# Two-layer post-norm network of gated FFNs, differential attention, pooling and recurrence

A Trainium2 kernel in raw Bass, and a series of changes to it. Each change is traced through the code, then its result is given.

The kernel runs the six phases of `ORDER` on 256 tokens, held in `x_tok` as two tiles of 128. The sync engine loads weight units into `raw`; the scalar engine copies each into `w_hi` as float32r, the vector engine writes the remainder to `w_lo`, and the tensor engine forms each product with these units in three matmuls. In an FFN phase the hidden chunks pass through `G`, are transposed through `T[0]`, are split into `hT_hi` and `hT_lo`, and are accumulated into the PSUM banks of `Y`. The vector engine then adds the residual and normalises, with `rstd` computed on GpSimd. Counting semaphores such as `hidT_lo`, `y_done`, `var_ready`, `rstd_ready` and `x_ready` order the engines, and the sync engine stores the last phase's columns as `x_ready` rises.

## The inputs

The reference program's inputs, by name, type and shape:

~~~text
x: float32 [1, 256, 1024]
positions: int32 [1, 256]
ln_gain: float32 [2, 3, 1024]
ln_bias: float32 [2, 3, 1024]
ffn1_w_in: float32 [2, 1024, 5632]
ffn1_w_out: float32 [2, 2816, 1024]
ffn2_w_in: float32 [2, 1024, 5632]
ffn2_w_out: float32 [2, 2816, 1024]
ab_w_in: float32 [1, 1024, 2048]
ab_w_o: float32 [1, 1024, 1024]
diff_lambda: float32 [1, 4, 64]
diff_subln: float32 [1, 128]
pool_w: float32 [1, 4, 128, 128]
pool_scale: float32 [1, 512]
c_w_in: float32 [1, 1024, 4096]
c_w_o: float32 [1, 1024, 1024]
c_norm: float32 [1, 128]
hgrn_gamma: float32 [2, 1024]
~~~

## The kernel

This version passes the check below. Parts that the changes do not touch are left out, as marked.

~~~python
from contextlib import ExitStack
import concourse.bass as bass
from concourse import mybir
ALU = mybir.AluOpType
ACT = mybir.ActivationFunctionType
AX = mybir.AxisListType
F32 = mybir.dt.float32
F32R = mybir.dt.float32r
I32 = mybir.dt.int32
U8 = mybir.dt.uint8
P = 128
D = 1024
SEQ = 256
TT = SEQ // P
KB = D // P
D_FF = 2816
FC = 256
NC = D_FF // FC
NPAIR = (NC - 3) // 2
NH = NC + 1
HEADS_A = 4
POOLS = (2, 4, 8, 16)
UNIT = 2048
RAW = 3
RING = 6
LEVELS = (64, 32, 16, 8, 4, 2, 1)
NL = len(LEVELS)
N_DECAY = NL + 2
DEPTH = 2
ALPHA = (2 * DEPTH) ** 0.25
LN_EPS = 1e-5
LAMBDA_INIT = 0.2
SM_SCALE = 64 ** -0.5
TWO_PI_1, TWO_PI_2, TWO_PI_3 = 6.28125, 0.0019350051879882812, 3.019916050561733e-07
ROUND = 1.5 * 2.0 ** 23
NEG = -1e30
C_ID = 0
C_CAUSAL = C_ID + P
C_INVF = C_CAUSAL + P
C_BAND = C_INVF + 32
C_DECAY = C_BAND + 4 * 3 * P
C_MASK = C_DECAY + N_DECAY * P
C_END = C_MASK + NL * P
ORDER = ("F0", "AB", "F1", "F2", "C", "F3")
def build(nc, x, positions, ln_gain, ln_bias, ffn1_w_in, ffn1_w_out, ffn2_w_in, ffn2_w_out, ab_w_in, ab_w_o,
          diff_lambda, diff_subln, pool_w, pool_scale, c_w_in, c_w_o, c_norm, hgrn_gamma, consts, out):
    with ExitStack() as ctx:
        def sb(name, shape, dt=F32):
            return ctx.enter_context(nc.sbuf_tensor(name, shape, dt))
        def sem(name):
            return ctx.enter_context(nc.semaphore(name))
        raw = sb("raw", [P, RAW, UNIT])
        w_hi = sb("w_hi", [P, RING, UNIT], F32R)
        w_lo = sb("w_lo", [P, RING, UNIT], F32R)
        x_tok = sb("x_tok", [P, TT, D])
        xT_hi = sb("xT_hi", [P, KB, SEQ], F32R)
        xT_lo = sb("xT_lo", [P, KB, SEQ], F32R)
        hT_hi = sb("hT_hi", [P, 2, 512], F32R)
        hT_lo = sb("hT_lo", [P, 2, 512], F32R)
        ffn_tok = sb("ffn_tok", [P, 2, TT, FC])
        ln_gb = sb("ln_gb", [P, 2, D])
        arena = sb("arena", [P, 8704])
        decay = sb("decay", [P, N_DECAY, P], F32R)
        level_mask = sb("level_mask", [P, NL, P], U8)
        ident = sb("ident", [P, P])
        causal = sb("causal", [P, P])
        stats = sb("stats", [P, TT, 2, 6])
        mv = sb("mv", [P, TT, 2])
        veps = sb("veps", [P, TT])
        rstd = sb("rstd", [P, TT])
        mhalf = sb("mhalf", [P, 8])
        cols = sb("cols", [P, 8])
        lam = sb("lam", [P, 8])
        sm_max = sb("sm_max", [P, TT, 2, 2])
        sm_sum = sb("sm_sum", [P, TT, 2, HEADS_A])
        sm_fac = sb("sm_fac", [P, TT, 4])
        eps_sum = sb("eps_sum", [P, TT, HEADS_A])
        pos_f = sb("pos_f", [P, TT])
        ssq = sb("ssq", [P, 2, 8])
        kq_own = sb("kq_own", [P, 2, TT, 2])
        pos_i = sb("pos_i", [P, TT], I32)
        psum = ctx.enter_context(nc.psum_tensor("psum", [P, 8, 512], F32))
        bank = [psum[:, i] for i in (0, 1, 4, 5, 2, 3, 6, 7)]
        pair = [psum[:, 2 * i:2 * i + 2] for i in (0, 2, 1, 3)]
        Y = [bank[0:2], bank[2:4]]
        G = bank[4:6]
        T = bank[6:8]
# ... lines 88 to 92 left out
        silu_ready, hid_ready, hidT_done, hidT_hi, hidT_lo = (
            sem("silu_ready"), sem("hid_ready"), sem("hidT_done"), sem("hidT_hi_ready"), sem("hidT_lo_ready"))
        y_done, var_ready, rstd_ready, x_ready = sem("y_done"), sem("var_ready"), sem("rstd_ready"), sem("x_ready")
        xT_done, xT_hi_ready, xT_lo_ready = sem("xT_done"), sem("xT_hi_ready"), sem("xT_lo_ready")
        dve_step, act_step, pool_step = sem("dve_step"), sem("act_step"), sem("pool_step")
        out_stored = sem("out_stored")
        S = {n: sem(n) for n in (
# ... lines 100 to 109 left out
        FFN_UNITS = 3 * NC
        AB_CHUNKS = (0, 1, 2, 3)
        OUT_UNITS = {"AB": (2, 3, 0, 1), "C": (0, 1, 2, 3)}
        GROUPS = 4
        SLOTS = [((0, 0), (1, 0), (0, 1), (1, 1))] + [((0, 0), (0, 1), (1, 0), (1, 1))] * (GROUPS - 1)
        C_CHUNKS = tuple((g, j) for g in range(GROUPS) for j in range(2))
# ... lines 116 to 121 left out
        N_UNITS = at
        AHEAD = 3
        FFN = {"F0": (0, ffn1_w_in, ffn1_w_out), "F1": (0, ffn2_w_in, ffn2_w_out),
               "F2": (1, ffn1_w_in, ffn1_w_out), "F3": (1, ffn2_w_in, ffn2_w_out)}
        NORMS = {"F0": (0, 0.5 / ALPHA), "AB": (1, 1.0 / ALPHA), "F1": (2, 0.5 / ALPHA),
                 "F2": (3, 0.5 / ALPHA), "C": (4, 1.0 / ALPHA), "F3": (5, 0.5 / ALPHA)}
        SILUS = {"F0": 0, "F1": 1, "F2": 2, "F3": 3}
        BEFORE_C = "F2" if "C" in ORDER else None
        BEFORE_AB = "F0" if "AB" in ORDER else None
# ... lines 131 to 151 left out
        def region(a, *shape):
# ... lines 153 to 160 left out
            return v
        def columns(parts):
            w = D // parts
            return [slice(i * w, (i + 1) * w) for i in range(parts)]
        def tile_half(a, t):
            return a.rearrange("p (j t f) -> p j t f", j=2, t=TT)[:, :, t]
# ... lines 167 to 205 left out
        LV = [pair[1], pair[3]]
        Y_MIX = {"AB": [bank[4:6], bank[0:2]], "C": [bank[4:6], bank[2:4]]}
        @block.sync
        def _(sp):
            def load_gate_up(n, n_static, w, kh, c):
                load_halves(n, n_static, w, kh, 2, 0, c)
            def load_halves(n, n_static, w, kh, parts, g0, c):
                if not (type(n) is int and n < RAW):
                    sp.wait_ge(lo_ready, n - RAW + 1)
# ... lines 215 to 224 left out
            for name in ORDER:
                s0 = phases[name]
                if name in FFN:
# ... lines 228 to 231 left out
                    if s0 == 0:
                        sp.dma_start(x_tok[:, 1], x[0, P:2 * P]).then_inc(x_landed[1], 16)
                    for kh in range(2):
                        load_gate_up(s0 + 2 + kh, s0 + 2 + kh, wi, kh, 1)
# ... lines 236 to 267 left out
            for t, parts in ((0, 2), (1, 4)):
                for cs in columns(parts):
                    scaled += 1
                    sp.wait_ge(x_ready, scaled)
                    sp.dma_start(out[0, t * P:(t + 1) * P, cs], x_tok[:, t, cs]).then_inc(out_stored, 16)
            sp.wait_ge(out_stored, 16 * 6)
        @block.scalar
        def _(act):
            steps = [0]
            def step(ins):
                steps[0] += 1
                ins.then_inc(act_step, 1)
                act.wait_ge(act_step, steps[0])
            def split_hi(n, i=None):
# ... lines 282 to 284 left out
                if i is None:
                    act.wait_ge(raw_landed[slot], 32 * (use + 1))
                    if n >= RING:
                        used, value, _ = used_by[n - RING]
                        act.wait_ge(used, value)
                else:
                    used, value, per_iteration = used_by[n - RING]
                    act.wait_ge(raw_landed[slot], i * (32 * RING // RAW) + 32 * (use + 1))
                    act.wait_ge(used, i * per_iteration + value)
                nc.scalar.copy(w_hi[:, n % RING], raw[:, slot]).then_inc(hi_ready, 1)
            def xT_split(m, t):
                for h in range(2):
# ... lines 297 to 299 left out
            def ffn_silu(name, t, c, g):
                act.wait_ge(chunk_done[t], c + (CHUNKS_BEFORE[name] + 1))
                nc.scalar.activation(ffn_tok[:, 0, t], g[:, 0:FC], ACT.Silu).then_inc(silu_ready, 1)
            def ffn_hidT(name, c, par):
                act.wait_ge(hidT_done, c + (SILUS[name] * NH + 1))
                nc.scalar.copy(hT_hi[:, par], T[0]).then_inc(hidT_hi, 1)
            def ffn(name, m):
                s0, hid = phases[name], 2 * SILUS[name] * NC
                if m:
                    xT_split(m, 0)
                split_hi(s0 + 3)
                ffn_silu(name, 0, 0, G[0])
                xT_split(m, 1)
                act.wait_ge(hid_ready, hid + 1)
                ffn_silu(name, 0, 1, G[1])
                split_hi(s0 + 4)
                ffn_silu(name, 1, 0, G[0])
                split_hi(s0 + 5)
                ffn_hidT(name, 0, 0)
                act.wait_ge(hid_ready, hid + 3)
                ffn_silu(name, 1, 1, G[1])
                split_hi(s0 + 6)
                split_hi(s0 + 7)
                ffn_hidT(name, 1, 1)
                if name == BEFORE_AB:
                    act.wait_ge(S["angles_ready"], 1)
                    nc.scalar.activation(sincos, ang[:, 4:6].rearrange("p a (t f) -> p a t f", t=TT), ACT.Sin
                                         ).then_inc(S["sincos_ready"], 1)
                    act.wait_ge(S["lambda_products"], 1)
                    nc.scalar.activation(lam[:, 2:4], lam[:, 0:2], ACT.Exp).then_inc(S["lambda_exps"], 1)
                if name == "F1" and BEFORE_C:
                    act.wait_ge(S["bound_args"], 1)
                    nc.scalar.activation(gam, gam, ACT.Exp).then_inc(S["bound_exps"], 1)
                with act.Fori(0, NPAIR) as i:
                    for par in range(2):
                        n, c = s0 + 8 + 3 * par, i * 2 + (2 + par)
                        for t in range(TT):
                            split_hi(n + t, i)
                            ffn_silu(name, t, c, G[t])
                        split_hi(n + 2, i)
                        ffn_hidT(name, c, par)
                n, c = s0 + FFN_UNITS - 1, NC - 1
                split_hi(n)
                split_hi(n + 1)
                for t in range(TT):
                    ffn_silu(name, t, c, G[t])
                    if t == 0:
                        split_hi(n + 2)
                    act.wait_ge(hidT_done, c + t + (SILUS[name] * NH + 1))
                    nc.scalar.copy(tile_half(hT_hi[:, 0], t), tile_half(T[0], t)).then_inc(hidT_hi, 1)
                    if t == 0:
                        split_hi(n + 3)
            def mix_ab(m):
                s0 = phases["AB"]
                k = CHUNKS_BEFORE["AB"]
                xT_split(m, 0)
                split_hi(s0 + AHEAD)
                xT_split(m, 1)
                for n in range(1, 4):
                    split_hi(s0 + AHEAD + n)
                split_hi(s0 + AHEAD + 4)
                act.wait_ge(chunk_done[0], k + 3)
                nc.scalar.copy(v_tok[:, 0], G[0]).then_inc(S["v_ready"], 1)
                for i in range(4):
                    act.wait_ge(S["qkT_done"], i + 1)
                    nc.scalar.activation((qT, kT)[i // 2][:, :, (i % 2) * P:(i % 2 + 1) * P],
                                         bank[i].rearrange("p (h f) -> p h f", h=4), ACT.Copy,
                                         scale=(SM_SCALE, 1.0)[i // 2]).then_inc(S["qkT_ready"], 1)
                split_hi(s0 + AHEAD + 5)
                act.wait_ge(chunk_done[1], k + 3)
                nc.scalar.copy(v_tok[:, 1], G[1]).then_inc(S["v_ready"], 1)
                exps(0)
                exps(1)
                wT_copy(0)
                split_hi(s0 + AHEAD + 6)
                u_copy(0)
                exps(2)
                wT_copy(1)
                split_hi(s0 + AHEAD + 7)
                u_copy(1)
                for b in range(2):
                    act.wait_ge(S["dT_done"], b + 1)
                    nc.scalar.copy(dT[:, 2 * b:2 * b + 2], bank[4 + b].rearrange("p (g f) -> p g f", g=2)
                                   ).then_inc(S["dT_ready"], 1)
                exps(3)
                wT_copy(2)
                act.wait_ge(S["pool_tables_landed"], 16 * 4)
                for g in range(4):
                    act.wait_ge(S["poolT_done"], g // 2 + 1)
                    nc.scalar.activation(xT_hi[:, 4 + g], bank[4 + g // 2][:, (g % 2) * SEQ:(g % 2 + 1) * SEQ],
                                         ACT.Copy, scale=cols[:, 2 + g:3 + g]).then_inc(S["poolT_hi"], 1)
                squares(0)
                wT_copy(3)
                split_hi(s0 + AHEAD + 8)
                split_hi(s0 + AHEAD + 9)
                squares(1)
                split_hi(s0 + AHEAD + 10)
                for t in range(TT):
                    act.wait_ge(S["oT_done"], t + 1)
                    nc.scalar.activation(xT_hi[:, 0:4, t * P:(t + 1) * P],
                                         bank[2 + t].rearrange("p (h f) -> p h f", h=4),
                                         ACT.Copy, scale=cols[:, 0:1]).then_inc(S["oT_hi"], 1)
                split_hi(s0 + AHEAD + 11)
# ... lines 403 to 413 left out
            def u_copy(t):
                act.wait_ge(chunk_done[t], CHUNKS_BEFORE["AB"] + 4)
                nc.scalar.copy(u_tok[:, t], G[t]).then_inc(S["u_ready"], 1)
# ... lines 417 to 429 left out
            def mix_c(m):
# ... lines 431 to 433 left out
                for g in range(GROUPS):
                    par = g % 2
                    for slot, (j, t) in enumerate(SLOTS[g]):
# ... lines 437 to 450 left out
                        else:
                            if g == 0:
                                act.wait_ge(S["bound_ready"], 1)
                            if g >= 2:
                                act.wait_ge(S["head_ready"], 4 * (g - 1))
                            nc.scalar.copy(val[:, par, t], src[:, 0:256]).then_inc(S["val_ready"], 1)
                            nc.scalar.activation(gate[:, par, t], src[:, 256:512], ACT.Sigmoid
                                                 ).then_inc(S["gate_sigmoid"], 1)
# ... lines 459 to 490 left out
            def log_decay(g):
# ... lines 492 to 494 left out
                if g >= 2:
                    act.wait_ge(S["exponents_done"], 4 * (g - 1))
                nc.scalar.copy(hT_hi[:, par].rearrange("p (t f) -> p t f", t=TT), logf).then_inc(S["logf_hi"], 1)
            def head_kqT(hd):
                act.wait_ge(S["kqT_done"], hd + 1)
# ... lines 500 to 525 left out
            act.dma_start(ident[:], consts[:, C_ID:C_ID + P]).then_inc(const_landed, 16)
            act.dma_start(x_tok[:, 0], x[0, 0:P]).then_inc(x_landed[0], 16)
            split_hi(0)
            xT_split(0, 0)
            split_hi(1)
            split_hi(2)
            for m, name in enumerate(ORDER):
                if name == "AB":
                    mix_ab(m)
# ... lines 535 to 539 left out
        def _(dve):
            steps = [0]
            def step(ins):
                steps[0] += 1
                ins.then_inc(dve_step, 1)
                dve.wait_ge(dve_step, steps[0])
            def split_lo(n, i=None):
                if n >= N_UNITS:
                    return
                dve.wait_ge(hi_ready, n + 1 if i is None else i * RING + (n + 1))
                nc.vector.tensor_tensor(w_lo[:, n % RING], raw[:, n % RAW], w_hi[:, n % RING].bitcast(F32),
                                        ALU.subtract).then_inc(lo_ready, 1)
            def xT_split(m, t):
                for h in range(2):
                    dve.wait_ge(xT_hi_ready, 4 * m + 2 * t + h + 1)
                    dst = (slice(None), slice(4 * h, 4 * h + 4), slice(t * P, (t + 1) * P))
                    nc.vector.tensor_tensor(xT_lo[dst], T[h].rearrange("p (k f) -> p k f", k=4),
                                            xT_hi[dst].bitcast(F32), ALU.subtract).then_inc(xT_lo_ready, 1)
            def norm_stats(name, t):
                n, factor = NORMS[name]
                y = Y if name in FFN else Y_MIX[name]
                for h in range(2):
                    dve.wait_ge(y_done, 4 * n + 2 * t + h + 1)
                    xs = x_tok[:, t, h * 512:(h + 1) * 512]
                    step(nc.vector.scalar_tensor_tensor(out=xs, in0=y[t][h], scalar=factor, in1=xs,
                                                        op0=ALU.mult, op1=ALU.add))
                    step(nc.vector.bn_stats(stats[:, t, h], xs))
                step(nc.vector.bn_aggr(mv[:, t], stats[:, t].rearrange("p a b -> p (a b)")))
                nc.vector.tensor_scalar(veps[:, t:t + 1], mv[:, t, 1:2], 1.0, LN_EPS / ALPHA ** 2, ALU.mult, ALU.add
                                        ).then_inc(var_ready, 1)
            def final_norm(name, t):
                norm_stats(name, t)
                norm_gain(name, t)
                norm_scale(name, t, columns(4))
            def norm_gain(name, t):
                n = NORMS[name][0]
                dve.wait_ge(var_ready, 2 * n + t + 1)
                dve.wait_ge(gb_landed, 32 * (n + 1))
                for h in range(2):
                    xs = x_tok[:, t, h * 512:(h + 1) * 512]
                    ins = nc.vector.scalar_tensor_tensor(out=xs, in0=xs, scalar=mv[:, t, 0:1],
                                                         in1=ln_gb[:, 0, h * 512:(h + 1) * 512],
                                                         op0=ALU.subtract, op1=ALU.mult)
                step(ins)
            def norm_scale(name, t, parts=columns(2)):
                n = NORMS[name][0]
                dve.wait_ge(rstd_ready, 2 * n + t + 1)
                for cs in parts:
                    nc.vector.scalar_tensor_tensor(out=x_tok[:, t, cs], in0=x_tok[:, t, cs], scalar=rstd[:, t:t + 1],
                                                   in1=ln_gb[:, 1, cs], op0=ALU.mult, op1=ALU.add).then_inc(x_ready, 1)
            def norm(name, t):
                norm_stats(name, t)
                norm_gain(name, t)
                norm_scale(name, t)
            def ffn_hidden(name, t, g, nth, hid):
                dve.wait_ge(silu_ready, nth + (2 * SILUS[name] * NC + 1))
                nc.vector.tensor_tensor(hid, g[:, FC:2 * FC], ffn_tok[:, 0, t], ALU.mult).then_inc(hid_ready, 1)
            def ffn_hidT(name, c, par):
                dve.wait_ge(hidT_hi, c + (SILUS[name] * NH + 1))
                nc.vector.tensor_tensor(hT_lo[:, par], T[0], hT_hi[:, par].bitcast(F32),
                                        ALU.subtract).then_inc(hidT_lo, 1)
            def ffn(name, m):
                s0 = phases[name]
                if m:
                    xT_split(m, 0)
                else:
                    split_lo(s0 + 2)
                if m:
                    norm(ORDER[m - 1], 1)
                else:
                    split_lo(s0 + 3)
                ffn_hidden(name, 0, G[0], 0, ffn_tok[:, 1, 0])
                if m:
                    split_lo(s0 + 3)
                xT_split(m, 1)
                ffn_hidden(name, 0, G[1], 1, ffn_tok[:, 0, 0])
                split_lo(s0 + 4)
                if name == BEFORE_C:
                    lower_bound(0)
                ffn_hidden(name, 1, G[0], 2, ffn_tok[:, 1, 1])
                split_lo(s0 + 5)
                ffn_hidT(name, 0, 0)
                ffn_hidden(name, 1, G[1], 3, ffn_tok[:, 0, 1])
                if name == "F1" and BEFORE_C:
                    layer_c_tables()
                if name == BEFORE_C:
                    lower_bound(1)
                split_lo(s0 + 6)
                split_lo(s0 + 7)
                ffn_hidT(name, 1, 1)
                if name == BEFORE_AB:
                    rope_tables()
                if name == "F1" and BEFORE_C:
                    lower_bound_args()
                if name == BEFORE_C:
                    lower_bound(2)
                    lower_bound(3)
                with dve.Fori(0, NPAIR) as i:
                    for par in range(2):
                        n, c = s0 + 8 + 3 * par, i * 2 + (2 + par)
                        for t in range(TT):
                            split_lo(n + t, i)
                            ffn_hidden(name, t, G[t], c * 2 + t, ffn_tok[:, 1, t])
                        split_lo(n + 2, i)
                        ffn_hidT(name, c, par)
                n, c = s0 + FFN_UNITS - 1, NC - 1
                if name == BEFORE_AB:
                    head_constants()
                split_lo(n)
                split_lo(n + 1)
                ffn_hidden(name, 0, G[0], c * 2, ffn_tok[:, 1, 0])
                split_lo(n + 2)
                last_hidT(name, 0)
                split_lo(n + 3)
                norm_stats(name, 0)
                ffn_hidden(name, 1, G[1], c * 2 + 1, ffn_tok[:, 1, 1])
                norm_gain(name, 0)
                last_hidT(name, 1)
                norm_scale(name, 0)
            def last_hidT(name, t):
                dve.wait_ge(hidT_hi, NC + t + SILUS[name] * NH)
                nc.vector.tensor_tensor(tile_half(hT_lo[:, 0], t), tile_half(T[0], t),
                                        tile_half(hT_hi[:, 0], t).bitcast(F32), ALU.subtract).then_inc(hidT_lo, 1)
            def rope_tables():
                dve.wait_ge(S["ab_tables_landed"], 16 * 5)
                step(nc.vector.tensor_copy(pos_f[:], pos_i[:]))
                a3 = ang[:, 0].rearrange("p (t f) -> p t f", t=TT)
                for t in range(TT):
                    step(nc.vector.tensor_scalar(a3[:, t], invf, pos_f[:, t:t + 1], None, ALU.mult))
                step(nc.vector.tensor_scalar(ang[:, 1], ang[:, 0], 0.15915494309189535, ROUND, ALU.mult, ALU.add))
                step(nc.vector.tensor_scalar(ang[:, 2], ang[:, 1], ROUND, None, ALU.subtract))
                src = ang[:, 0]
                for part in (TWO_PI_1, TWO_PI_2, TWO_PI_3):
                    step(nc.vector.scalar_tensor_tensor(out=ang[:, 3], in0=ang[:, 2], scalar=-part, in1=src,
                                                        op0=ALU.mult, op1=ALU.add))
                    src = ang[:, 3]
                step(nc.vector.tensor_scalar(ang[:, 4], ang[:, 3], 3.1415925, -3.1415925, ALU.min, ALU.max))
                step(nc.vector.tensor_scalar(ang[:, 1], ang[:, 4], -1.0, None, ALU.mult))
                step(nc.vector.tensor_tensor(ang[:, 1], ang[:, 1], ang[:, 4], ALU.max))
                nc.vector.tensor_scalar(ang[:, 5], ang[:, 1], -1.0, 1.5707963267948966, ALU.mult, ALU.add
                                        ).then_inc(S["angles_ready"], 1)
                for a in range(2):
                    ins = nc.vector.tensor_tensor_reduce(out=ang[:, 2], in0=lamv[:, 2 * a], in1=lamv[:, 2 * a + 1],
                                                         scale=1.0, scalar=0.0, op0=ALU.mult, op1=ALU.add,
                                                         accum_out=lam[:, a:a + 1])
                    if a == 0:
# ... lines 686 to 688 left out
            def head_constants():
                dve.wait_ge(S["lambda_exps"], 1)
                step(nc.vector.tensor_tensor(lam[:, 4:5], lam[:, 3:4], lam[:, 2:3], ALU.subtract))
                step(nc.vector.tensor_scalar(lam[:, 5:6], lam[:, 4:5], LAMBDA_INIT, None, ALU.subtract))
                factor = (1.0 - LAMBDA_INIT) * P ** 0.5
                step(nc.vector.tensor_scalar(cols[:, 0:1], cols[:, 0:1], factor, None, ALU.mult))
            def rope(i, t):
                dve.wait_ge(chunk_done[t], CHUNKS_BEFORE["AB"] + i + 1)
# ... lines 697 to 708 left out
                nc.vector.tensor_tensor(o[:, :, 0], o[:, :, 0], tmp[:, :, 0], ALU.subtract)
                nc.vector.tensor_tensor(o[:, :, 1], o[:, :, 1], tmp[:, :, 1], ALU.add).then_inc(S["rope_done"], 1)
            def mix_ab(m):
                s0 = phases["AB"]
                xT_split(m, 0)
                norm(ORDER[m - 1], 1)
                split_lo(s0 + AHEAD)
                dve.wait_ge(S["sincos_ready"], 1)
                rope(0, 0)
                xT_split(m, 1)
                split_lo(s0 + AHEAD + 1)
                rope(1, 0)
                split_lo(s0 + AHEAD + 2)
                rope(0, 1)
                split_lo(s0 + AHEAD + 3)
                rope(1, 1)
                split_lo(s0 + AHEAD + 4)
                split_lo(s0 + AHEAD + 5)
                maxima(0)
                maxima(1)
                weights(0)
                weights(1)
                split_lo(s0 + AHEAD + 6)
                maxima(2)
                weights(2)
                split_lo(s0 + AHEAD + 7)
                maxima(3)
                weights(3)
                for g in range(4):
                    dve.wait_ge(S["poolT_hi"], 2 * (g // 2) + 2)
                    nc.vector.scalar_tensor_tensor(
                        out=xT_lo[:, 4 + g], in0=bank[4 + g // 2][:, (g % 2) * SEQ:(g % 2 + 1) * SEQ],
                        scalar=cols[:, 2 + g:3 + g], in1=xT_hi[:, 4 + g].bitcast(F32),
                        op0=ALU.mult, op1=ALU.subtract).then_inc(S["poolT_lo"], 1)
                split_lo(s0 + AHEAD + 8)
                split_lo(s0 + AHEAD + 9)
                for t in range(TT):
                    dve.wait_ge(S["o_rms"], t + 1)
                    nc.vector.tensor_tensor(o_tok[:, t].rearrange("p (h f) -> p h f", h=4),
                                            T[t].rearrange("p (h f) -> p h f", h=4),
                                            ssq[:, 1, 4 * t:4 * t + 4].unsqueeze(2).to_broadcast([P, 4, P]),
                                            ALU.mult).then_inc(S["o_ready"], 1)
                split_lo(s0 + AHEAD + 10)
                for t in range(TT):
                    dve.wait_ge(S["oT_hi"], t + 1)
                    nc.vector.scalar_tensor_tensor(
                        out=xT_lo[:, 0:4, t * P:(t + 1) * P], in0=bank[2 + t].rearrange("p (h f) -> p h f", h=4),
                        scalar=cols[:, 0:1], in1=xT_hi[:, 0:4, t * P:(t + 1) * P].bitcast(F32),
                        op0=ALU.mult, op1=ALU.subtract).then_inc(S["oT_lo"], 1)
                split_lo(s0 + AHEAD + 11)
                norm("AB", 0)
# ... lines 760 to 805 left out
            def mix_c(m):
# ... lines 807 to 809 left out
                for g in range(GROUPS):
                    par = g % 2
                    for slot, (j, t) in enumerate(SLOTS[g]):
# ... lines 813 to 823 left out
                        if j == 0:
# ... lines 825 to 831 left out
                            nc.vector.scalar_tensor_tensor(out=f, in0=f, scalar=1e-18, in1=lb,
                                                           op0=ALU.max, op1=ALU.add).then_inc(S["f_ready"], 1)
                            for h in range(2):
                                hs = slice(h * P, (h + 1) * P)
# ... lines 836 to 888 left out
            def head_scores(hd):
# ... lines 890 to 897 left out
                for l in range(NL):
                    order += [(l + lead, 0)] * (l + lead < NL) + [(l, 1)]
                written = {}
                for l, t in order:
                    if l:
                        dve.wait_ge(dve_step, written[t])
# ... lines 904 to 921 left out
                        scalar=ssq[:, 1, col:col + 1], in1=gate[:, g % 2, t, (hd % 2) * P:(hd % 2 + 1) * P],
                        op0=ALU.mult, op1=ALU.mult).then_inc(S["head_ready"], 1)
            def oT_split(p):
                dve.wait_ge(S["headT_hi"], p + 1)
                dst = xT_lo[:, 2 * p:2 * p + 2].rearrange("p h f -> p (h f)")
                src = xT_hi[:, 2 * p:2 * p + 2].rearrange("p h f -> p (h f)")
                nc.vector.scalar_tensor_tensor(out=dst, in0=bank[0], scalar=cols[:, 1:2], in1=src.bitcast(F32),
                                               op0=ALU.mult, op1=ALU.subtract).then_inc(S["headT_lo"], 1)
            split_lo(0)
            xT_split(0, 0)
            split_lo(1)
            for m, name in enumerate(ORDER):
                if name == "AB":
                    mix_ab(m)
                elif name == "C":
                    mix_c(m)
                else:
                    ffn(name, m)
            final_norm(ORDER[-1], 1)
        @block.gpsimd
        def _(pool):
            steps = [0]
            def step(ins):
                steps[0] += 1
                ins.then_inc(pool_step, 1)
                pool.wait_ge(pool_step, steps[0])
            step(nc.gpsimd.memset(mhalf[:], -0.5))
            def load_gb(n):
                l, j = divmod(n, 3)
                for a, src in enumerate((ln_gain, ln_bias)):
                    pool.dma_start(ln_gb[:, a], src[l, j:j + 1].to_broadcast([P, D])).then_inc(gb_landed, 16)
            def norm(n):
                for t in range(TT):
                    pool.wait_ge(var_ready, 2 * n + t + 1)
                    nc.gpsimd.tensor_tensor(rstd[:, t:t + 1], veps[:, t:t + 1], mhalf[:, 0:1], ALU.pow
                                            ).then_inc(rstd_ready, 1)
            pool.wait_ge(x_landed[TT - 1], 16)
            with nc.allow_non_contiguous_dma(reason="a few columns of parameters"):
                pool.dma_start(causal[:], consts[:, C_CAUSAL:C_CAUSAL + P]).then_inc(S["ab_tables_landed"], 16)
                pool.dma_start(pos_i[:], positions[0].rearrange("(t p) -> p t", p=P)
# ... lines 962 to 973 left out
            load_gb(0)
            for n, name in enumerate(ORDER):
                if name == "AB":
                    for t in range(TT):
                        pool.wait_ge(S["eps_ready"], t + 1)
                        pool.wait_ge(S["o_squares"], t + 1)
                        step(nc.gpsimd.tensor_tensor(ssq[:, 0, 4 * t:4 * t + 4], ssq[:, 0, 4 * t:4 * t + 4],
                                                     eps_sum[:, t], ALU.add))
                        nc.gpsimd.tensor_tensor(ssq[:, 1, 4 * t:4 * t + 4], ssq[:, 0, 4 * t:4 * t + 4],
                                                mhalf[:, 0:4], ALU.pow).then_inc(S["o_rms"], 1)
# ... lines 984 to 1004 left out
        def _(pe):
            def xT(m, t):
                for h in range(2):
                    if m:
                        pe.wait_ge(x_ready, 4 * (m - 1) + 2 * t + h + 1)
                    elif h == 0:
                        pe.wait_ge(x_landed[t], 16)
                    if t:
                        pe.wait_ge(xT_lo_ready, 4 * m + h + 1)
                    for k in range(4):
                        ins = nc.tensor.transpose(T[h][:, k * P:(k + 1) * P],
                                                  x_tok[:, t, (4 * h + k) * P:(4 * h + k + 1) * P], ident[:])
                    ins.then_inc(xT_done, 1)
            def three_passes(dst, a_hi, a_lo, b_hi, b_lo, first, last):
                nc.tensor.matmul(dst, a_hi, b_hi, start=first, stop=False)
                nc.tensor.matmul(dst, a_hi, b_lo, start=False, stop=False)
                return nc.tensor.matmul(dst, a_lo, b_hi, start=False, stop=last)
            FIRST, SECOND = range(4), range(4, KB)
            def project(n, i, t, g, blocks=range(KB)):
                for kh in range(2):
                    kks = [kk for kk in blocks if kk // 4 == kh]
                    if not kks:
                        continue
                    pe.wait_ge(lo_ready, n + kh + 1 if i is None else i * RING + (n + kh + 1))
                    slot = (n + kh) % RING
                    for kk in kks:
                        k, ts = kk % 4, slice(t * P, (t + 1) * P)
                        ins = three_passes(g, xT_hi[:, kk, ts], xT_lo[:, kk, ts],
                                           w_hi[:, slot, k * 512:(k + 1) * 512], w_lo[:, slot, k * 512:(k + 1) * 512],
                                           kk == 0, kk == KB - 1)
                    if kk == KB - 1:
                        ins.then_inc(chunk_done[t], 1)
                    elif t == TT - 1 and kk == 3:
                        ins.then_inc(unit_used, 1)
            def first_chunks(m, n):
                if m == 0:
                    xT(0, 0)
                for h, blocks in enumerate((FIRST, SECOND)):
                    pe.wait_ge(xT_lo_ready, 4 * m + 1 + h)
                    project(n, None, 0, G[0], blocks)
                project(n + 2, None, 0, G[1], FIRST)
                xT(m, 1)
                project(n + 2, None, 0, G[1], SECOND)
                pe.wait_ge(xT_lo_ready, 4 * m + 4)
            def rows(n, i, t, a_hi, a_lo, first, last, free, y=Y, ks=(0, 1), hs=(0, 1)):
                pe.wait_ge(lo_ready, n + 1 if i is None else i * RING + (n + 1))
                slot = n % RING
                order = [(k, h) for h in hs for k in range(2)] if last else [(k, h) for k in ks for h in range(2)]
                for k, h in order:
                    cs = slice(k * D + h * 512, k * D + (h + 1) * 512)
                    ins = three_passes(y[t][h], a_hi(k), a_lo(k), w_hi[:, slot, cs], w_lo[:, slot, cs],
                                       first and k == 0, last and k == 1)
                    if last and k == 1:
                        ins.then_inc(y_done, 1)
                if free and not last and 1 in ks:
                    ins.then_inc(unit_used, 1)
            def down(name, n, i, c, par, t, first, last, ks=(0, 1), hs=(0, 1)):
                if t == 0 or last_chunk(c):
                    pe.wait_ge(hidT_lo, c + (SILUS[name] * NH + 1) + (t if last_chunk(c) else 0))
                o = t * P
                rows(n, i, t, lambda k: hT_hi[:, par, k * SEQ + o:k * SEQ + o + P],
                     lambda k: hT_lo[:, par, k * SEQ + o:k * SEQ + o + P], first, last, t == TT - 1, ks=ks, hs=hs)
            def last_chunk(c):
                return type(c) is int and c == NC - 1
            def hidden_T(name, readings, tiles=(0, 1)):
                for t, (nth, src) in zip(tiles, readings):
                    pe.wait_ge(hid_ready, nth + (2 * SILUS[name] * NC + 1))
                    for j in range(2):
                        ins = nc.tensor.transpose(T[0][:, j * SEQ + t * P:j * SEQ + (t + 1) * P],
                                                  src[:, j * P:(j + 1) * P], ident[:])
                ins.then_inc(hidT_done, 1)
            def ffn(name, m):
                s0, hid = phases[name], 2 * SILUS[name] * NC
                first_chunks(m, s0)
                pe.wait_ge(hid_ready, hid + 1)
                project(s0, None, 1, G[0])
                pe.wait_ge(hid_ready, hid + 2)
                project(s0 + 2, None, 1, G[1], FIRST)
                hidden_T(name, ((0, ffn_tok[:, 1, 0]), (2, ffn_tok[:, 1, 1])))
                project(s0 + 2, None, 1, G[1], SECOND)
                for t in range(TT):
                    down(name, s0 + 4, None, 0, 0, t, True, False)
                hidden_T(name, ((1, ffn_tok[:, 0, 0]), (3, ffn_tok[:, 0, 1])))
                with pe.Fori(0, NPAIR) as i:
                    for par in range(2):
                        n, c = s0 + 5 + 3 * par, i * 2 + (2 + par)
                        for t in range(TT):
                            pe.wait_ge(hid_ready, c * 2 + (hid - 1 + t))
                            project(n, i, t, G[t])
                        for t in range(TT):
                            down(name, n + 2, i, c - 1, (1 + par) % 2, t, False, False)
                        hidden_T(name, ((c * 2, ffn_tok[:, 1, 0]), (c * 2 + 1, ffn_tok[:, 1, 1])))
                a, c = s0 + FFN_UNITS - 4, NC - 1
                pe.wait_ge(hid_ready, c * 2 + (hid - 1))
                project(a, None, 0, G[0])
                pe.wait_ge(hid_ready, c * 2 + hid)
                project(a, None, 1, G[1], FIRST)
                down(name, a + 2, None, c - 1, 1, 0, False, False, (0,))
                hidden_T(name, ((c * 2, ffn_tok[:, 1, 0]),), (0,))
                down(name, a + 2, None, c - 1, 1, 0, False, False, (1,))
                down(name, a + 3, None, c, 0, 0, False, True)
                project(a, None, 1, G[1], SECOND)
                down(name, a + 2, None, c - 1, 1, 1, False, False, (0,))
                hidden_T(name, ((c * 2 + 1, ffn_tok[:, 1, 1]),), (1,))
                down(name, a + 2, None, c - 1, 1, 1, False, False, (1,))
                down(name, a + 3, None, c, 0, 1, False, True, hs=(0,))
                if m + 1 < len(ORDER):
                    xT(m + 1, 0)
                down(name, a + 3, None, c, 0, 1, False, True, hs=(1,))
            def mix_ab(m):
                s0 = phases["AB"]
                u0 = s0 + 2 * len(AB_CHUNKS)
                def scores(it):
                    hp, t = it // 2, it % 2
                    if it >= 2:
                        pe.wait_ge(S["weightsT_ready"], it - 1)
                    for h in range(2):
                        for c in range(2):
                            rs = slice(64 * c, 64 * c + 64)
                            ins = nc.tensor.matmul(score[t][:, c, h], qT[rs, 2 * hp + h, t * P:(t + 1) * P],
                                                   kT[rs, 2 * hp + h, 0:P * (t + 1)], start=True, stop=True)
                    ins.then_inc(S["scores_done"], 1)
                def weights_T(it):
                    t = it % 2
                    pe.wait_ge(S["weights_ready"], it + 1)
                    for h in range(2):
                        for kb in range(t + 1):
# ... lines 1132 to 1135 left out
                def outputs(it):
                    hp, t = it // 2, it % 2
                    pe.wait_ge(S["weightsT_ready"], it + 1)
                    for h in range(2):
                        hs = slice((2 * hp + h) * P, (2 * hp + h + 1) * P)
                        for kb in range(t + 1):
                            ins = nc.tensor.matmul(T[t][:, hs], wT[t][:, h, kb], v_tok[:, kb, hs],
                                                   start=kb == 0, stop=kb == t)
                    if hp == 1:
                        ins.then_inc(S["o_done"], 1)
                def out_rows(t, i, ks=(0, 1), hs=(0, 1)):
                    j = OUT_UNITS["AB"][i]
                    ts = slice(t * P, (t + 1) * P)
                    rows(u0 + i, None, t, lambda k: xT_hi[:, 2 * j + k, ts], lambda k: xT_lo[:, 2 * j + k, ts],
                         i == 0, i == 3, t == TT - 1, Y_MIX["AB"], ks, hs)
                first_chunks(m, s0)
                for j in range(2):
# ... lines 1153 to 1218 left out
            def mix_c(m):
# ... lines 1220 to 1283 left out
                out_rows(u0, 1, 3, hs=(1,))
            def out_rows(u0, t, j, ks=(0, 1), hs=(0, 1)):
                pe.wait_ge(S["headT_lo"], j + 1)
                if t == 0 and j == 0:
# ... lines 1288 to 1394 left out
_INS = ["x", "positions", "ln_gain", "ln_bias", "ffn1_w_in", "ffn1_w_out", "ffn2_w_in", "ffn2_w_out", "ab_w_in",
        "ab_w_o", "diff_lambda", "diff_subln", "pool_w", "pool_scale", "c_w_in", "c_w_o", "c_norm", "hgrn_gamma"]
def kernel(**inputs):
# ... lines 1398 to 1402 left out
    for name in _INS:
        a = np.ascontiguousarray(inputs[name])
        arrays[f"in_{name}"] = a
        args.append(nc.dram_tensor(f"in_{name}", a.shape, mybir.dt.from_np(a.dtype), kind="ExternalInput").ap())
    arrays["shape_constants"] = shape_constants()
    args.append(nc.dram_tensor("shape_constants", (P, C_END), F32, kind="ExternalInput").ap())
    args.append(nc.dram_tensor("out_x", (1, SEQ, D), F32, kind="ExternalOutput").ap())
# ... lines 1410 to 1413 left out
~~~

## The check

Each version is built for the chip and then run in the instruction-level simulator with its race detector on. The run must end, and the outputs must be finite and agree with the reference within bounds. A version can fail by a data race (a PSUM bank conflict among them), a semaphore race, a deadlock, NaN or inf, wrong values, a read of memory that it has not written, or a refusal by the build. The simulator fills memory that was never written with NaN and refuses most reads of bytes that still belong to an earlier tile.

## Change 1, to the kernel above

~~~diff
--- before.py
+++ after.py
@@ -564,7 +564,9 @@
                     step(nc.vector.scalar_tensor_tensor(out=xs, in0=y[t][h], scalar=factor, in1=xs,
                                                         op0=ALU.mult, op1=ALU.add))
                     step(nc.vector.bn_stats(stats[:, t, h], xs))
-                step(nc.vector.bn_aggr(mv[:, t], stats[:, t].rearrange("p a b -> p (a b)")))
+                variance(t, 2)
+            def variance(t, parts):
+                step(nc.vector.bn_aggr(mv[:, t], stats[:, t, 0:parts].rearrange("p a b -> p (a b)")))
                 nc.vector.tensor_scalar(veps[:, t:t + 1], mv[:, t, 1:2], 1.0, LN_EPS / ALPHA ** 2, ALU.mult, ALU.add
                                         ).then_inc(var_ready, 1)
             def final_norm(name, t):
@@ -652,10 +654,11 @@
                 last_hidT(name, 0)
                 split_lo(n + 3)
                 norm_stats(name, 0)
+                norm_gain(name, 0)
                 ffn_hidden(name, 1, G[1], c * 2 + 1, ffn_tok[:, 1, 1])
-                norm_gain(name, 0)
+                norm_scale(name, 0, columns(2)[:1])
                 last_hidT(name, 1)
-                norm_scale(name, 0)
+                norm_scale(name, 0, columns(2)[1:])
             def last_hidT(name, t):
                 dve.wait_ge(hidT_hi, NC + t + SILUS[name] * NH)
                 nc.vector.tensor_tensor(tile_half(hT_lo[:, 0], t), tile_half(T[0], t),
~~~

The change moves the `bn_aggr` and `veps` steps into a new `variance` function that reads `stats[:, t, 0:parts]`, and in `ffn` runs `norm_gain` before the last `ffn_hidden` and one half of `norm_scale` before `last_hidT(name, 1)`. Two things are to be checked: whether `variance(t, 2)` aggregates exactly the entries `bn_stats` wrote, and whether `xT` overwrites `T[0]` only after `last_hidT(name, 1)` has read it.

`bn_stats` fills `stats[:, t, h]` for `h` in `range(2)`, and `stats` is declared `[P, TT, 2, 6]`. `variance(t, 2)` slices `0:2`, so `bn_aggr` reads twelve values per partition. Both writes go through `step`, which waits for them to finish first. The `veps` line and its one `var_ready` increment follow as part of the same call. The aggregate covers exactly the written entries.

In F0, `hidT_lo` gets two increments before the loop, eight inside it and two from `last_hidT`, so it reaches 12 only when `last_hidT(name, 1)` has read `T[0]`. On the tensor engine, `down(name, a + 3, None, c, 0, 1, False, True, hs=(0,))` waits for 10 + 1 + 1 = 12, and `xT(m + 1, 0)` comes after it in program order. The first half's `x_ready` now comes earlier, but the transposes still stand behind that wait. Matmuls start in program order, as the Trainium skill's page "TensorE: Matmul & The Clock Gate" states. `T[0]` is free when they write it.

Verdict: it passes the check.

Result: the version passed the check.

## Change 2, to the kernel above

~~~diff
--- before.py
+++ after.py
@@ -652,10 +652,11 @@
                 last_hidT(name, 0)
                 split_lo(n + 3)
                 norm_stats(name, 0)
+                norm_gain(name, 0)
                 ffn_hidden(name, 1, G[1], c * 2 + 1, ffn_tok[:, 1, 1])
-                norm_gain(name, 0)
+                norm_scale(name, 0, columns(2)[:1])
                 last_hidT(name, 1)
-                norm_scale(name, 0)
+                norm_scale(name, 0, columns(2)[1:])
             def last_hidT(name, t):
                 dve.wait_ge(hidT_hi, NC + t + SILUS[name] * NH)
                 nc.vector.tensor_tensor(tile_half(hT_lo[:, 0], t), tile_half(T[0], t),
@@ -1046,13 +1047,14 @@
                 xT(m, 1)
                 project(n + 2, None, 0, G[1], SECOND)
                 pe.wait_ge(xT_lo_ready, 4 * m + 4)
-            def rows(n, i, t, a_hi, a_lo, first, last, free, y=Y, ks=(0, 1), hs=(0, 1)):
+            def rows(n, i, t, a_hi, a_lo, first, last, free, y=Y, ks=(0, 1), hs=(0, 1), quarters=False):
                 pe.wait_ge(lo_ready, n + 1 if i is None else i * RING + (n + 1))
                 slot = n % RING
-                order = [(k, h) for h in hs for k in range(2)] if last else [(k, h) for k in ks for h in range(2)]
-                for k, h in order:
-                    cs = slice(k * D + h * 512, k * D + (h + 1) * 512)
-                    ins = three_passes(y[t][h], a_hi(k), a_lo(k), w_hi[:, slot, cs], w_lo[:, slot, cs],
+                parts = [(h, 0, 512) for h in hs] if not quarters else [(h, q, 256) for h in hs for q in (0, 256)]
+                order = [(k, p) for p in parts for k in range(2)] if last else [(k, p) for k in ks for p in parts]
+                for k, (h, q, w) in order:
+                    cs = slice(k * D + h * 512 + q, k * D + h * 512 + q + w)
+                    ins = three_passes(y[t][h][:, q:q + w], a_hi(k), a_lo(k), w_hi[:, slot, cs], w_lo[:, slot, cs],
                                        first and k == 0, last and k == 1)
                     if last and k == 1:
                         ins.then_inc(y_done, 1)
~~~

The change moves `norm_gain` and half of `norm_scale` earlier at the end of the vector `ffn`, and lets `rows` split each half into two 256-column parts under a `quarters` flag that defaults to False. Two things are to be checked: whether `xT` writes `T[0]` only after `last_hidT(name, 1)` has read it, and whether `rows` without `quarters` issues the same matmuls and `y_done` increments as before.

`last_hidT(name, 1)` reads `T[0]` and then makes the last increment of `hidT_lo` in its phase: number 12 in F0, after two before the loop, eight in it and one from `last_hidT(name, 0)`. The tensor engine's `down` for chunk `c` = 10 and tile 1 waits for exactly 12, and `xT(m + 1, 0)` is placed after that `down`. The earlier `x_ready` for columns 0 to 511 satisfies the wait inside `xT`, which the tensor engine reaches after the other one. The read is finished before the overwrite.

With `quarters` False, `parts` is `[(h, 0, 512) for h in hs]`. Then `q` is 0, `w` is 512, `cs` has its old bounds, and `y[t][h][:, 0:512]` is the whole bank. For a last call the order is still `h` outer and `k` inner. The other branch now follows `hs`, but every printed non-last call leaves it at `(0, 1)`. One `y_done` increment follows `k == 1` per half. The matmuls and counts are unchanged.

Verdict: it passes the check.

Result: the version passed the check.

## Change 3, on top of change 2

This one passes the check and is taken as given; a later change starts from it.

~~~diff
--- before.py
+++ after.py
@@ -1055,7 +1055,7 @@
                 for k, (h, q, w) in order:
                     cs = slice(k * D + h * 512 + q, k * D + h * 512 + q + w)
                     ins = three_passes(y[t][h][:, q:q + w], a_hi(k), a_lo(k), w_hi[:, slot, cs], w_lo[:, slot, cs],
-                                       first and k == 0, last and k == 1)
+                                       first and k == 0, last and k == 1 and q + w == 512)
                     if last and k == 1:
                         ins.then_inc(y_done, 1)
                 if free and not last and 1 in ks:
~~~

## Change 4, to the kernel above

~~~diff
--- before.py
+++ after.py
@@ -652,10 +652,11 @@
                 last_hidT(name, 0)
                 split_lo(n + 3)
                 norm_stats(name, 0)
+                norm_gain(name, 0)
                 ffn_hidden(name, 1, G[1], c * 2 + 1, ffn_tok[:, 1, 1])
-                norm_gain(name, 0)
+                norm_scale(name, 0, columns(2)[:1])
                 last_hidT(name, 1)
-                norm_scale(name, 0)
+                norm_scale(name, 0, columns(2)[1:])
             def last_hidT(name, t):
                 dve.wait_ge(hidT_hi, NC + t + SILUS[name] * NH)
                 nc.vector.tensor_tensor(tile_half(hT_lo[:, 0], t), tile_half(T[0], t),
~~~

The change runs `norm_gain(name, 0)` before the last `ffn_hidden` and splits `norm_scale(name, 0)` into two halves placed before and after `last_hidT(name, 1)`. Two things are to be checked: whether `xT` overwrites `T[0]` only after `last_hidT(name, 1)` has read it, and whether the waits on `gb_landed` and `rstd_ready` can be met without any vector work now placed after them.

`last_hidT(name, 1)` subtracts from `T[0]` and increments `hidT_lo` on completion. In F0 that is increment 12, after ten from `ffn_hidT` and one from `last_hidT(name, 0)`. On the tensor engine the tile 1 `down` of chunk 10 waits for 10 + 1 + 1 = 12, and `xT(m + 1, 0)` follows it in program order. The first half's earlier `x_ready` cannot carry the transposes past that wait, so `T[0]` has been read when they write it.

`norm_gain` needs `gb_landed` at `32 * (n + 1)`. Each `load_gb` adds 32 and has no wait of its own. The previous phase's `ln_gb` is last read in `norm(ORDER[m - 1], 1)`, early in this same `ffn`. `norm_scale` needs `rstd_ready` at `2 * n + 1`, which GpSimd adds after `var_ready` reaches `2 * n + 1`, and `norm_stats(name, 0)` has already issued that increment. The work now placed later adds to `hid_ready` and `hidT_lo`, which only the scalar and tensor engines wait for in the printed code. Neither wait depends on it, and `x_ready` still gains two.

Verdict: it passes the check.

Result: the version passed the check.

## Change 5, to the kernel above

~~~diff
--- before.py
+++ after.py
@@ -937,7 +937,7 @@
                     mix_c(m)
                 else:
                     ffn(name, m)
-            final_norm(ORDER[-1], 1)
+            norm(ORDER[-1], 1)
         @block.gpsimd
         def _(pool):
             steps = [0]
~~~

The change replaces the closing `final_norm(ORDER[-1], 1)` on the vector engine with `norm(ORDER[-1], 1)`, so that the last scaling runs over the default `columns(2)` instead of `columns(4)`. Two things are to be checked: whether `x_ready` reaches every value of `scaled` that the output loop on `sp` waits for, and whether each output `dma_start` reads only columns of `x_tok` already scaled.

`norm_scale` increments `x_ready` once per entry of `parts`. The five earlier phases add four each, which makes 20, and F3's tile 0 adds two, which makes 22. The output loop on `sp` raises `scaled` six times, twice for tile 0 and four times for tile 1. Its first store reads the columns announced by increment 21, so its waits run from 21 to 26. `norm(ORDER[-1], 1)` uses the default `columns(2)`, so tile 1 adds only two and the total ends at 24.

The stores that wait for 23 and 24 read columns 0 to 255 and 256 to 511 of tile 1. Increment 23 already covers columns 0 to 511, so neither store reads an unscaled column.

The third store of tile 1 waits for 25. The call to `norm` is the last line of the vector program, and no other printed line increments `x_ready`. The count stays at 24, `sp` never passes that wait, and `sp.wait_ge(out_stored, 16 * 6)` behind it is never reached. The kernel cannot end.

Verdict: it deadlocks.

Result: the version deadlocked.

~~~text
DeadlockException: Deadlock detected!
simulate(): machine quiescent with 5 timeline(s) still parked — deadlock:
  The program has branches, so an instruction said to be still to come may never run.
  Core 0: SP is stuck at I-731 (DMACopy, kernel.py:272): x_ready (Sem120) is 24 and must be >= 25. Everything found on this core that adds to it has run; DVE I-3059 (TensorScalarPtr, kernel.py:588) is the last in program order.
  Core 0: PL is stuck at I-6638 (EventSemaphore, just after kernel.py:956): barrier_Pool_Activation_PE_DVE_SP_gather (Sem96) is 3 and must be >= 4. SP I-6635 (Drain, just after kernel.py:272) would add 1, but comes 3 instructions after I-731, where SP is stuck.
[cut]
~~~

## Change 6, on top of change 3

~~~diff
--- before.py
+++ after.py
@@ -64,7 +64,7 @@
         level_mask = sb("level_mask", [P, NL, P], U8)
         ident = sb("ident", [P, P])
         causal = sb("causal", [P, P])
-        stats = sb("stats", [P, TT, 2, 6])
+        stats = sb("stats", [P, TT, 4, 6])
         mv = sb("mv", [P, TT, 2])
         veps = sb("veps", [P, TT])
         rstd = sb("rstd", [P, TT])
@@ -564,11 +564,24 @@
                     step(nc.vector.scalar_tensor_tensor(out=xs, in0=y[t][h], scalar=factor, in1=xs,
                                                         op0=ALU.mult, op1=ALU.add))
                     step(nc.vector.bn_stats(stats[:, t, h], xs))
-                step(nc.vector.bn_aggr(mv[:, t], stats[:, t].rearrange("p a b -> p (a b)")))
+                variance(t, 2)
+            def variance(t, parts):
+                step(nc.vector.bn_aggr(mv[:, t], stats[:, t, 0:parts].rearrange("p a b -> p (a b)")))
                 nc.vector.tensor_scalar(veps[:, t:t + 1], mv[:, t, 1:2], 1.0, LN_EPS / ALPHA ** 2, ALU.mult, ALU.add
                                         ).then_inc(var_ready, 1)
             def final_norm(name, t):
-                norm_stats(name, t)
+                n, factor = NORMS[name]
+                for c, cs in enumerate(columns(4)):
+                    if c != 1:
+                        dve.wait_ge(y_done, 4 * n + 3 + c // 2 + c // 3)
+                        ys = slice(0, 512) if c == 0 else cs
+                        xs = x_tok[:, t, ys]
+                        y = Y[t][c // 2][:, 256 * (c % 2):256 * (c % 2) + ys.stop - ys.start]
+                        step(nc.vector.scalar_tensor_tensor(out=xs, in0=y, scalar=factor, in1=xs,
+                                                            op0=ALU.mult, op1=ALU.add))
+                    ins = nc.vector.bn_stats(stats[:, t, c], x_tok[:, t, cs])
+                step(ins)
+                variance(t, 4)
                 norm_gain(name, t)
                 norm_scale(name, t, columns(4))
             def norm_gain(name, t):
@@ -1060,12 +1073,13 @@
                         ins.then_inc(y_done, 1)
                 if free and not last and 1 in ks:
                     ins.then_inc(unit_used, 1)
-            def down(name, n, i, c, par, t, first, last, ks=(0, 1), hs=(0, 1)):
+            def down(name, n, i, c, par, t, first, last, ks=(0, 1), hs=(0, 1), quarters=False):
                 if t == 0 or last_chunk(c):
                     pe.wait_ge(hidT_lo, c + (SILUS[name] * NH + 1) + (t if last_chunk(c) else 0))
                 o = t * P
                 rows(n, i, t, lambda k: hT_hi[:, par, k * SEQ + o:k * SEQ + o + P],
-                     lambda k: hT_lo[:, par, k * SEQ + o:k * SEQ + o + P], first, last, t == TT - 1, ks=ks, hs=hs)
+                     lambda k: hT_lo[:, par, k * SEQ + o:k * SEQ + o + P], first, last, t == TT - 1, ks=ks, hs=hs,
+                     quarters=quarters)
             def last_chunk(c):
                 return type(c) is int and c == NC - 1
             def hidden_T(name, readings, tiles=(0, 1)):
@@ -1109,10 +1123,11 @@
                 down(name, a + 2, None, c - 1, 1, 1, False, False, (0,))
                 hidden_T(name, ((c * 2 + 1, ffn_tok[:, 1, 1]),), (1,))
                 down(name, a + 2, None, c - 1, 1, 1, False, False, (1,))
+                ends = m + 1 == len(ORDER)
                 down(name, a + 3, None, c, 0, 1, False, True, hs=(0,))
-                if m + 1 < len(ORDER):
+                if not ends:
                     xT(m + 1, 0)
-                down(name, a + 3, None, c, 0, 1, False, True, hs=(1,))
+                down(name, a + 3, None, c, 0, 1, False, True, hs=(1,), quarters=ends)
             def mix_ab(m):
                 s0 = phases["AB"]
                 u0 = s0 + 2 * len(AB_CHUNKS)
~~~

The change has the last `down` produce its final half in quarters, and makes `final_norm` take statistics over four column blocks in an enlarged `stats`. Two things are to be checked: whether the vector engine may read the first quarter of `Y[1][1]` while matmuls write the second quarter of that bank, and whether each `y_done` threshold in `final_norm` matches the increment for the columns it reads.

`Y[1]` is `bank[2:4]`, so `Y[1][1]` is `psum[:, 5]`, one bank. With `quarters=ends` in F3, `rows` runs `k` = 0 and 1 for columns 0 to 255, increments `y_done`, then starts six matmuls for columns 256 to 511 with no wait between. `final_norm` at `c` = 2 waits for that first increment and reads `Y[1][1]` columns 0 to 255 on all 128 partitions. No semaphore holds the tensor engine's later writes back from this read. The columns differ, but the Trainium skill's page "PSUM — Partial Sum Buffer" says two engines on one bank and quadrant collide even at disjoint columns.

The thresholds themselves match. Five phases leave `y_done` at 20, tile 0 of F3 brings 22, and tile 1's first half 23. The quarters bring 24 and 25. `4 * n + 3 + c // 2 + c // 3` with `n` = 5 gives 23, 24 and 25 for `c` = 0, 2 and 3. The count 24 covers the columns read but says nothing of the second quarter's writes to the same bank, so the `c` = 2 read races with them.

Verdict: it fails with a data race.

Result: the version failed with a data race.

~~~text
PsumBankConflict: PSUM bank conflict (core 0): DVE READ(psum) and the earlier PE WRITE(psum) both use PSUM bank 5, partitions 0-31, and nothing orders them: the earlier instruction is PE instruction #4570 and engine DVE is only synchronized with PE instructions through #4564. Two engines may not access one 2048-byte PSUM bank within the same 32-partition quadrant at the same time, reads included and whether or not their bytes overlap (here partitions 0-127 on PE and 0-127 on DVE): the bank is one single-ported RAM per partition and the hardware does not arbitrate. On trn2 the NEFF runs to completion and NRT reports TRAINIUM_NC_ERROR_TYPE_PSUM_COLLISION (NRT_EXEC_COMPLETED_WITH_ERR, code 1004), a colliding read can return corrupted data and a colliding Activation or DVE write is mostly dropped; measured for every pairing of a PE write, an Activation read or write and a DVE read or write in one block, clean across quadrants and across banks. Order the two with a semaphore wait, or put them on different banks. (neuron-cc's scheduler fences such pairs, in a pass concourse does not run; Tile serializes the accesses to each PSUM bank.)
[cut]
~~~
